# A change to a kernel

A Trainium2 kernel in Tile for eight cores. Each change is traced through the code before it is run; then its result is given, and at the end why.

## The inputs

From the reference program:

~~~python
D_MODEL = 1024
BATCH = 1
SEQ = 512
DEPTH = 1
ROPE_THETA = 10000.0
NORM_EPS = 1e-6
GN_EPS = 1e-5
RET_HEADS = 4
RET_DK = 64
RET_DV = 128
RET_CHUNK = 128
NSA_HEADS = 8
NSA_KV_HEADS = 2
NSA_DK = 64
NSA_GROUP = NSA_HEADS // NSA_KV_HEADS
CMP_BLOCK = 32
CMP_STRIDE = 16
CMP_HID = 256
SLC_BLOCK = 64
SLC_TOPK = 16
SLC_LOCAL = 2
WINDOW = 512
NSA_QBLOCK = 128
SEL_BIG = 1e9
NEG = -1e30
D_RET = RET_HEADS * RET_DV
D_NSA = NSA_HEADS * NSA_DK
D_MIX = D_RET + D_NSA
RET_QK = RET_HEADS * RET_DK
NSA_KV = NSA_KV_HEADS * NSA_DK
NSA_GATES = 3 * NSA_HEADS
SPLITS = [RET_QK, RET_QK, D_RET, D_RET, D_NSA] + [NSA_KV] * 6 + [NSA_GATES]
IN_COLS = sum(SPLITS)
D_FF = 2816
CONV_WIDTH = 3
kernel_name = 'hybrid_retention_nsa_convffn_sandwich'
_drawn_inputs = setup_float32
def setup_float32(seed: int = 0) -> dict:
    key = jax.random.key(0)
    ks = jax.random.split(key, 20)
    L = DEPTH
    def nrm(k, shape, scale):
        return jax.random.normal(k, shape, jnp.float32) * scale
    def gain(k, shape):
        return 1.0 + 0.02 * jax.random.normal(k, shape, jnp.float32)
    return {
        'x': nrm(ks[0], (BATCH, SEQ, D_MODEL), 1.0),
        'norm_mix_pre': gain(ks[1], (L, D_MODEL)),
        'w_in': nrm(ks[2], (L, D_MODEL, IN_COLS), D_MODEL ** -0.5),
        'ret_gn_w': gain(ks[3], (L, D_RET)),
        'cmp_k_pos': nrm(ks[4], (L, CMP_BLOCK, NSA_DK), 0.02),
        'cmp_k_w1': nrm(ks[5], (L, CMP_BLOCK * NSA_DK, CMP_HID), (CMP_BLOCK * NSA_DK) ** -0.5),
        'cmp_k_w2': nrm(ks[6], (L, CMP_HID, NSA_DK), CMP_HID ** -0.5),
        'cmp_v_pos': nrm(ks[7], (L, CMP_BLOCK, NSA_DK), 0.02),
        'cmp_v_w1': nrm(ks[8], (L, CMP_BLOCK * NSA_DK, CMP_HID), (CMP_BLOCK * NSA_DK) ** -0.5),
        'cmp_v_w2': nrm(ks[9], (L, CMP_HID, NSA_DK), CMP_HID ** -0.5),
        'w_out': nrm(ks[10], (L, D_MIX, D_MODEL), D_MIX ** -0.5),
        'norm_mix_post': gain(ks[11], (L, D_MODEL)),
        'norm_ffn_pre': gain(ks[12], (L, D_MODEL)),
        'ffn_w_up': nrm(ks[13], (L, D_MODEL, 2 * D_FF), D_MODEL ** -0.5),
        'ffn_conv': nrm(ks[14], (L, CONV_WIDTH, 2 * D_FF), CONV_WIDTH ** -0.5),
        'ffn_w_down': nrm(ks[15], (L, D_FF, D_MODEL), D_FF ** -0.5),
        'norm_ffn_post': gain(ks[16], (L, D_MODEL)),
    }
def setup_float32(seed=0):
    import zlib
    import numpy as np
    out = dict(_drawn_inputs(seed))
    spreads = {}
    factors = {'ret_gn_w': 3.929,
     'cmp_k_pos': 64.0,
     'cmp_v_pos': 6.579,
     'norm_mix_post': 3.439,
     'norm_ffn_pre': 3.483,
     'norm_ffn_post': 17.482}
    for name, (base, spread) in spreads.items():
        noise = np.random.default_rng([zlib.crc32(name.encode()), seed]).standard_normal(out[name].shape)
        drawn = base * np.exp(spread * noise) if base else spread * noise
        out[name] = __import__('jax').numpy.asarray(drawn.astype(out[name].dtype))
    for name, factor in factors.items():
        out[name] = (out[name] * factor).astype(out[name].dtype)
    return out
def setup_inputs():
    return {k: jnp.asarray(v).astype(jnp.bfloat16) for k, v in setup_float32(0).items()}
~~~

## The kernel

This version passes the check below.

~~~python
from contextlib import ExitStack
import numpy as np
import ml_dtypes
import concourse.bass as bass
from concourse import mybir
from concourse.libnrt import PhysicalAddress, get_dma_mask_from_physical, logical_to_physical_core_id
BF = mybir.dt.bfloat16
F32 = mybir.dt.float32
AF = mybir.ActivationFunctionType
ALU = mybir.AluOpType
AX = mybir.AxisListType
ET = mybir.EngineType
GROUPS = [list(range(8))]
EPS = 1e-6
GN_EPS = 1e-5
NEG = -1e30
def input_shard_spec():
    r4 = ("core_b", "hbm")
    r8 = ("core_a", "core_b", "hbm")
    return {
        "cmp_k_w1": (None, r4, None),
        "cmp_v_w1": (None, r4, None),
        "cmp_k_pos": (None, r4, None),
        "cmp_v_pos": (None, r4, None),
        "ret_gn_w": (None, r8),
    }
def _bf(a):
    return np.ascontiguousarray(np.asarray(a, dtype=np.float32).astype(ml_dtypes.bfloat16))
def _tables():
    inv = 1.0 / (10000.0 ** (np.arange(0, 64, 2, dtype=np.float64) / 64))
    p = np.arange(128)
    t = np.arange(512)
    ang = inv[p % 32][:, None] * t[None, :]
    cs = np.stack([np.cos(ang), np.sin(ang)], 1)
    ret = np.zeros((4, 128, 2, 512))
    for h in range(4):
        lg = np.log(1.0 - 2.0 ** (-5.0 - h))
        f = np.exp(lg * (t - 256.0))
        ret[h, :64] = cs[:64] * f
        ret[h, 64:] = cs[64:] / f * 0.125
    rot = np.zeros((64, 64))
    for d in range(32):
        rot[d + 32, d] = -1.0
        rot[d, d + 32] = 1.0
    q = np.arange(128)
    c = {}
    m1 = np.where(q[None, :] <= q[:, None], 0.0, NEG)
    m01 = np.concatenate([m1, 0 * m1, m1], 1)
    tri = np.where(q[:, None] <= q[None, :], 1.0, 0.0)
    r2 = np.zeros((128, 128))
    r2[:64, :64] = rot
    r2[64:, 64:] = rot
    c["r2"] = r2
    idup = np.zeros((128, 128))
    idup[:64, :64] = np.eye(64)
    idup[:64, 64:] = np.eye(64)
    idup[64:] = idup[:64]
    c["idup"] = idup
    rdup = np.zeros((128, 128))
    rdup[:64, :64] = rot
    rdup[:64, 64:] = rot
    rdup[64:] = rdup[:64]
    c["rdup"] = rdup
    c["m01"] = m01
    c["tri"] = tri
    n = np.arange(32)
    ok = np.zeros((128, 4, 32))
    for i in range(4):
        ok[:, i, :] = ((16 * n + 31)[None, :] <= (128 * i + q)[:, None]) & (n < 31)[None, :]
    c["mc"] = np.where(ok > 0, 0.0, NEG).reshape(128, 128)
    c["ok"] = ok.reshape(128, 128)
    ce = 16 * n + 31
    ca = inv[p % 32][:, None] * ce[None, :]
    c["ccos"] = np.cos(ca)
    c["csin"] = np.sin(ca)
    names = list(c)
    offs, o = {}, 0
    for k in names:
        offs[k] = (o, c[k].shape[1])
        o += c[k].shape[1]
    return _bf(np.concatenate([c[k] for k in names], 1)), offs, _bf(cs.reshape(128, 1024)), _bf(ret.reshape(4, 128, 1024))
def kernel(tc, ins, outs):
    from concourse.masks import make_identity
    nc = tc.nc
    V, S, T, G = nc.vector, nc.scalar, nc.tensor, nc.gpsimd
    const_np, offs, cs_np, ret_np = _tables()
    const_d = nc.inline_tensor(const_np, name="tconst")
    cs_d = nc.inline_tensor(cs_np, name="tcs")
    ret_d = nc.inline_tensor(ret_np, name="tret")
    x = ins["x"][0]
    w_in = ins["w_in"][0].rearrange("(k p) c -> p k c", p=128)
    w_out = ins["w_out"][0]
    w_up = ins["ffn_w_up"][0].rearrange("(k p) c -> p k c", p=128)
    w_dn = ins["ffn_w_down"][0]
    out = outs[0][0]
    with (
        tc.sbuf_pool(name="sb", bufs=1) as sb,
        tc.sbuf_pool(name="wk", bufs=2) as wk,
        tc.tile_pool(name="ps", bufs=1, space=bass.MemoryType.PSUM) as ps,
        tc.manual_schedule(engines={ET.PE, ET.Activation, ET.DVE, ET.Pool, ET.SP}),
        ExitStack() as es,
    ):
        def mm(dt=F32, shape=(128, 512)):
            return ps.tile(list(shape), dt, name="mm", tag="mm", bufs=4)
        def tpb(shape=(128, 1024)):
            return ps.tile(list(shape), BF, name="tp", tag="tp", bufs=2)
        def ob(shape=(128, 512)):
            return ps.tile(list(shape), F32, name="ob", tag="ob", bufs=2)
        hall = sb.tile([128, 8, 124], BF, name="hall")
        stall = sb.tile([128, 8, 24], F32, name="stall")
        rcvR = sb.tile([128, 8, 64], BF, name="rcvR")
        rcvN = sb.tile([128, 8, 64], BF, name="rcvN")
        h2x = [sb.tile([128, 8, 2, 64], BF, name=f"h2a{q}") for q in range(1, 4)]
        h2y = [sb.tile([128, 8, 64], BF, name=f"h2b{hf}") for hf in range(2)]
        rcvF = sb.tile([128, 3, 8, 64], BF, name="rcvF")
        cc = es.enter_context(tc.collective(
            replica_groups=GROUPS, sems=12,
            shared_outs=[hall[:], stall[:], rcvR[:], rcvN[:], *[h[:] for h in h2y + h2x], rcvF[:]],
        ))
        sems = list(cc.sems)
        def gather(dst, src):
            sem = sems.pop()
            cc.wait_inc(sem, cc.remote_dma_broadcast_einops(dst, src, remote_sem=sem, repeat="R p f -> S p R f"),
                        acquire=[dst])
        def a2a(snd, rcv):
            sem = sems.pop()
            cc.wait_inc(sem, cc.remote_dma_broadcast_einops(rcv, snd, remote_sem=sem, rearrange="R p S f -> S p R f"),
                        acquire=[rcv])
        x_sb = [sb.tile([128, 2, 1024], BF, name=f"x_sb{h}", tag=f"f{h}") for h in range(2)]
        for i in range(4):
            nc.sync.dma_start(out=x_sb[i // 2][:, i % 2], in_=x[128 * i:128 * (i + 1), :])
        nw = sb.tile([8, 128], BF, name="nw")
        S.dma_start(out=nw[:], in_=ins["norm_mix_pre"][0].rearrange("(k p) -> k p", p=128))
        posw = sb.tile([8, 128], BF, name="posw")
        S.dma_start(out=posw[:, 0:64], in_=ins["cmp_k_pos"][0])
        S.dma_start(out=posw[:, 64:128], in_=ins["cmp_v_pos"][0])
        dmy = sb.tile([128, 2], F32, name="dmy")
        epst = sb.tile([128, 1], F32, name="epst")
        V.memset(epst[:], EPS)
        S.activation(dmy[:, 0:1], epst[:], AF.Abs_reciprocal_sqrt)
        zt = sb.tile([128, 512], BF, name="zt")
        V.memset(zt[:], 0.0)
        pv = V.partition_id()
        gp = G.partition_id()
        n0 = V.snap((pv // 2) % 2)
        l0 = V.snap((pv % 2) * 8)
        s1 = V.snap(1 - n0)
        p1 = V.snap(pv % 2)
        r2_ = V.snap((pv // 2) * 2)
        lt = T.snap((T.partition_id() % 2) * 8)
        ga = G.snap((gp // 4) * 4)
        gb_ = G.snap((gp // 4) * 4 + 2)
        ident = sb.tile([128, 128], BF, name="ident")
        make_identity(nc, ident[:])
        gepst = sb.tile([128, 1], F32, name="gepst")
        V.memset(gepst[:], GN_EPS)
        one = sb.tile([128, 128], BF, name="one")
        V.memset(one[:], 1.0)
        cst = sb.tile([128, const_np.shape[1]], BF, name="cst")
        def C(nm, rows=128):
            o, n = offs[nm]
            return cst[0:rows, o:o + n]
        pid = nc.sync.partition_id()
        g = pid // 4
        b = (pid // 2) % 2
        p = pid % 2
        rh = pid // 2
        h0 = g * 4 + p * 2 + b
        h1 = g * 4 + p * 2 + 1 - b
        fc = nc.s_assert_within(pid * 384 - ((pid + 1) // 8) * 256, 0, 2432)
        wq = sb.tile([128, 8, 128], BF, name="wq")
        wkk = sb.tile([128, 8, 64], BF, name="wkk")
        wr = sb.tile([128, 8, 128], BF, name="wr")
        wc = sb.tile([128, 8, 128], BF, name="wc")
        wt = sb.tile([128, 8, 195], BF, name="wt")
        wg = sb.tile([128, 8, 24], BF, name="wg")
        def wload(dst, off, n=64):
            nc.sync.dma_start(out=dst, in_=w_in[:, :, bass.ds(off, n)])
        wload(wkk[:], b * 256 + g * 64 + 2304)
        wload(wq[:, :, 0:64], h0 * 64 + 1536)
        wload(wq[:, :, 64:128], h1 * 64 + 1536)
        cs = sb.tile([128, 2, 512], BF, name="cs")
        nc.sync.dma_start(out=cs[:], in_=cs_d[:, :].rearrange("p (a t) -> p a t", a=2))
        ncut = offs["tri"][0]
        nc.sync.dma_start(out=cst[:, 0:ncut], in_=const_d[:, 0:ncut])
        wload(wc[:, :, 0:64], g * 64 + 2048)
        wload(wc[:, :, 64:128], g * 64 + 2176)
        w1 = sb.tile([128, 8, 256], BF, name="w1")
        nc.sync.dma_start(out=w1[0:64], in_=ins["cmp_k_w1"][0].rearrange("(l d) h -> d l h", d=64))
        nc.sync.dma_start(out=w1[64:128], in_=ins["cmp_v_w1"][0].rearrange("(l d) h -> d l h", d=64))
        nc.sync.dma_start(out=cst[:, ncut:], in_=const_d[:, ncut:])
        rcs = sb.tile([128, 2, 512], BF, name="rcs")
        nc.sync.dma_start(
            out=rcs[:], in_=ret_d[bass.ds(rh, 1), :, :].rearrange("o p (a t) -> p (o a) t", a=2)
        )
        wload(wr[:, :, 0:64], rh * 64)
        wload(wr[:, :, 64:128], rh * 64 + 256)
        wload(wg[:], 2816, 24)
        wload(wt[:, :, 0:64], b * 256 + g * 64 + 2432)
        wload(wt[:, :, 64:128], pid * 64 + 512)
        wload(wt[:, :, 131:195], pid * 64 + 1024)
        w2 = sb.tile([128, 2, 2, 64], BF, name="w2")
        nc.sync.dma_start(out=w2[:, 0], in_=ins["cmp_k_w2"][0].rearrange("(m p) c -> p m c", p=128))
        nc.sync.dma_start(out=w2[:, 1], in_=ins["cmp_v_w2"][0].rearrange("(m p) c -> p m c", p=128))
        gn = sb.tile([128, 64], BF, name="gn")
        nc.sync.dma_start(out=gn[:], in_=ins["ret_gn_w"][0:1, :].to_broadcast([128, 64]))
        cw = sb.tile([3, 2, 384], BF, name="cw")
        xo = sb.tile([128, 512], BF, name="xo")
        wb = sb.tile([128, 2, 512], BF, name="wb")
        nf = sb.tile([8, 128], BF, name="nf")
        def late_loads():
            nc.sync.dma_start(
                out=cw[:],
                in_=ins["ffn_conv"][0].rearrange("w (s c) -> w s c", s=2)[:, :, bass.ds(fc, 384)],
            )
            nc.sync.dma_start(out=nf[:], in_=ins["norm_ffn_pre"][0].rearrange("(k p) -> k p", p=128))
            for hf in range(2):
                nc.sync.dma_start(out=xo[64 * hf:64 * hf + 64], in_=x[bass.ds(pid * 64, 64), 512 * hf:512 * hf + 512])
                wbv = wb[64 * hf:64 * hf + 64]
                if hf:
                    wuload(1, 0, None)
                for j, nm in enumerate(("norm_mix_post", "norm_ffn_post")):
                    nc.sync.dma_start(
                        out=wbv[:, j], in_=ins[nm][0:1, 512 * hf:512 * hf + 512].to_broadcast([64, 512]),
                    )
        def warm(n):
            wm = mm()
            for _ in range(n):
                T.matmul(wm[:], zt[:, 0:128], zt[:], start=True, stop=True)
        warm(3)
        nwp = mm(BF, (128, 1024))
        nwT = sb.tile([128, 8], F32, name="nwT")
        ss = sb.tile([128, 4], F32, name="ss")
        hT = sb.tile([128, 8, 512], BF, name="hT", tag="h8")
        def sumsq(i, e):
            junk = wk.tile([128, 1024], BF, name="junk", tag="cv0")
            if e is S:
                S.activation(junk[:], x_sb[i // 2][:, i % 2], AF.Square, accum_out=ss[:, i:i + 1])
            else:
                e.scalar_tensor_tensor(
                    out=junk[:], in0=x_sb[i // 2][:, i % 2], scalar=1.0, in1=x_sb[i // 2][:, i % 2],
                    op0=ALU.mult, op1=ALU.mult, accum_out=ss[:, i:i + 1],
                )
        sumsq(0, V)
        sumsq(1, S)
        y2 = sb.tile([128, 4, 2, 64], BF, name="y2")
        G.memset(y2[:], 0.0)
        rs = sb.tile([128, 4], F32, name="rs")
        dg = sb.tile([128, 4, 128], BF, name="dg")
        def rsdg(h):
            hs = slice(2 * h, 2 * h + 2)
            S.activation(rs[:, hs], ss[:, hs], AF.Abs_reciprocal_sqrt, bias=epst[:], scale=1.0 / 1024)
            G.tensor_tensor(out=dg[:, hs], in0=ident[:].unsqueeze(1).to_broadcast([128, 2, 128]),
                            in1=rs[:, hs].unsqueeze(2).to_broadcast([128, 2, 128]), op=ALU.mult)
        rsdg(0)
        sumsq(2, S)
        sumsq(3, S)
        rsdg(1)
        blk2 = sb.tile([128, 128], F32, name="blk2")
        for hf in range(2):
            r = slice(64 * hf, 64 * hf + 64)
            G.tensor_scalar(out=blk2[r].rearrange("p (a q) -> p a q", a=2),
                            in0=ident[r, r].unsqueeze(1).to_broadcast([64, 2, 64]), scalar1=1.0 / 1024, scalar2=None, op0=ALU.mult)
        for h in range(2):
            tps = [tpb(), tpb()] if h == 0 else [mm(BF, (128, 1024)) for _ in range(3)]
            tvs = [tp[:].rearrange("p (k t) -> p k t", k=4) for tp in tps]
            src = [tvs[2][:, k - 6] if h == 1 and k > 5 else tvs[k // 4][:, k % 4] for k in range(8)]
            for i in (2 * h, 2 * h + 1):
                for k in range(8):
                    T.transpose(src[k][:, 128 * (i - 2 * h):128 * (i - 2 * h + 1)],
                                x_sb[h][:, i % 2, 128 * k:128 * (k + 1)], ident[:])
                if i == 0:
                    T.transpose(nwp[:, 0:8], nw[:], ident[0:8, 0:8])
                    V.tensor_copy(nwT[:], nwp[:, 0:8])
            for k in range(8):
                dst = hT[:, k, 256 * h:256 * h + 256]
                if h == 0 or k < 6:
                    V.tensor_scalar(out=dst, in0=src[k], scalar1=nwT[:, k:k + 1], scalar2=None, op0=ALU.mult)
                else:
                    S.activation(dst, src[k], AF.Copy, scale=nwT[:, k:k + 1])
        def proj(w, n, pt=None, ks=range(8)):
            pt = mm() if pt is None else pt
            for k in ks:
                T.matmul(pt[0:n, :], w[:, k, :], hT[:, k, :], start=(k == 0), stop=(k == 7))
            return pt
        hT16 = hT[:].rearrange("p k (n l) -> p k n l", l=16)
        def cproj(pt, ks):
            for k in ks:
                T.matmul(pt[:, 0:256].rearrange("p (n l) -> p n l", l=8), wc[:, k, :], hT16[:, k, :, bass.ds(lt, 8)],
                         start=(k == 0), stop=(k == 7))
        def xcopy(pt, n):
            xb = wk.tile([128, 512], BF, name="xb", tag="xb")
            S.copy(xb[0:n], pt[0:n, :])
            return xb
        def ropeab(xb, n, tab):
            ab = wk.tile([128, 2, 512], BF, name="ab", tag="cv1")
            V.tensor_mul(ab[0:n, 0], xb[0:n], tab[0:n, 0])
            V.tensor_mul(ab[0:n, 1], xb[0:n], tab[0:n, 1])
            return ab
        vNR = sb.tile([128, 4, 128], BF, name="vNR")
        vN = vNR[:, :, 0:64]
        vR = vNR[:, :, 64:128]
        gr = sb.tile([128, 4, 67], F32, name="gr")
        gth = sb.tile([128, 4, 67], F32, name="gth")
        sg = sb.tile([128, 4, 64], F32, name="sg")
        gg = (pv // 4) * 4 + (pv % 2) * 2
        gb = (pv // 2) % 2
        def gatecols():
            goffs = [(gb + 1) * 8 + gg + gb, (gb + 1) * 8 + gg + 1 - gb, gg + gb]
            for j, go in enumerate(goffs):
                V.tensor_copy(wt[:, :, 128 + j:129 + j], wg[:, :, bass.ds(V.snap(go), 1)])
        def tokproj(h, pt=None, only=None):
            pt = mm() if pt is None else pt
            pw = pt[:, 0:390].rearrange("p (i c) -> p i c", i=2)
            for ii in range(2) if only is None else (only,):
                i = 2 * h + ii
                for k in range(8):
                    T.matmul(pw[:, ii], hT[:, k, 128 * i:128 * i + 128], wt[:, k, :], start=(k == 0), stop=(k == 7))
            return pw
        def tokevac(h, pw):
            sl = slice(2 * h, 2 * h + 2)
            rsl = rs[:, sl].unsqueeze(2)
            V.tensor_mul(gr[:, sl], pw[:, :, 128:195], rsl.to_broadcast([128, 2, 67]))
            V.tensor_mul(vNR[:, sl], pw[:, :, 0:128], rsl.to_broadcast([128, 2, 128]))
        def tokgate(h):
            sl = slice(2 * h, 2 * h + 2)
            S.activation(gth[:, sl], gr[:, sl], AF.Tanh, scale=0.5)
            V.scalar_tensor_tensor(out=sg[:, sl], in0=gth[:, sl, 3:67], scalar=1.0, in1=gr[:, sl, 3:67],
                                   op0=ALU.add, op1=ALU.mult)
        negm = sb.tile([128, 4, 2], F32, name="negm")
        rsum = sb.tile([128, 4, 2], F32, name="rsum")
        sviews, pbs, pTs = {}, {}, {}
        def scores01():
            scs = [ob(), ob()]
            for h in range(2):
                T.matmul(scs[h][:, 0:384], ident[:], C("m01"), start=True, stop=False, skip_group_check=True)
            for i, o in ((0, 0), (1, 128)):
                for h in range(2):
                    hs = slice(64 * h, 64 * h + 64)
                    T.matmul(scs[h][:, o:o + 128 * i + 128], qT[hs, 128 * i:128 * i + 128], kT[hs, 0:128 * i + 128],
                             start=False, stop=True, skip_group_check=True)
            sviews[0] = [scs[h][:, 0:128] for h in range(2)]
            sviews[1] = [scs[h][:, 128:384] for h in range(2)]
        def scores(i):
            L = 128 * (i + 1)
            scs = [mm(), mm()] if i == 2 else [ob(), ob()]
            for h in range(2):
                hs = slice(64 * h, 64 * h + 64)
                T.matmul(scs[h][:, 0:L], qT[hs, 128 * i:L], kT[hs, 0:L], start=True, stop=False, skip_group_check=True)
            for h in range(2):
                T.matmul(scs[h][:, 128 * i:L], ident[:], C("m01")[:, 0:128], start=False, stop=True, skip_group_check=True)
            sviews[i] = [scs[h][:, 0:L] for h in range(2)]
        def smax(i):
            for h in range(2):
                V.tensor_reduce(out=negm[:, i, h:h + 1], in_=sviews[i][h], axis=AX.X, op=ALU.max, negate=True)
        def sexp(i):
            pb = sb.tile([128, 2, 128 * (i + 1)], BF, name=f"pb{i}")
            pbs[i] = pb
            for h in range(2):
                S.activation(pb[:, h], sviews[i][h], AF.Exp, bias=negm[:, i, h:h + 1], accum_out=rsum[:, i, h:h + 1])
        def ptrans(i):
            L = 128 * (i + 1)
            tp = tpb()
            tv = tp[:, 0:2 * L].rearrange("p (h k) -> p h k", h=2)
            for h in range(2):
                for j in range(i + 1):
                    T.transpose(tv[:, h, 128 * j:128 * j + 128], pbs[i][:, h, 128 * j:128 * j + 128], ident[:])
            pT = sb.tile([128, 2, L], BF, name=f"pT{i}")
            pTs[i] = pT
            if i < 3:
                V.tensor_copy(pT[:], tv)
            return lambda e, h: (e.copy if e is S else e.tensor_copy)(pT[:, h], tv[:, h])
        def pvmm(i):
            for h in range(2):
                for j in range(i + 1):
                    T.matmul(oN[h][:, i], pTs[i][:, h, 128 * j:128 * j + 128], vN[:, j], start=(j == 0), stop=(j == i))
        def combine(s_, n):
            pm = mm()
            T.matmul(pm[:, 0:n], blk2[:], s_, start=True, stop=True)
            return pm
        def rsqrt(src, nm, bias=True):
            sd = sb.tile([128, 1], F32, name=f"sd{nm}")
            S.activation(sd[:], src, AF.Abs_reciprocal_sqrt, bias=epst[:] if bias else 0.0)
            return sd
        ppos = tpb((128, 8))
        T.transpose(ppos[:], posw[:], ident[0:8, 0:8])
        posT = sb.tile([128, 8], BF, name="posT")
        qT = sb.tile([128, 512], BF, name="qT")
        kT = sb.tile([128, 512], BF, name="kT")
        pk_ = mm()
        rp = mm()
        for _ in range(4):
            T.matmul(rp[:], zt[:, 0:128], zt[:], start=True, stop=True)
        for k in range(8):
            o = 64 * (k % 2)
            T.matmul(pk_[o:o + 64, :], wkk[:, k, :], hT[:, k, :], start=(k < 2), stop=(k >= 6))
            if k == 4:
                T.matmul(rp[:], one[:], dg[:].rearrange("p i t -> p (i t)"), start=True, stop=True)
        rbc = sb.tile([128, 512], BF, name="rbc")
        V.tensor_copy(posT[:], ppos[:])
        V.tensor_copy(rbc[:], rp[:])
        csr = sb.tile([128, 2, 512], BF, name="csr")
        V.tensor_mul(csr[:], cs[:], rbc[:].unsqueeze(1).to_broadcast([128, 2, 512]))
        xbk = xcopy(pk_, 128)
        S.activation(dmy[:, 1:2], epst[:], AF.Exp)
        abk = ropeab(xbk, 128, csr)
        rcr = sb.tile([128, 2, 512], BF, name="rcr")
        G.tensor_tensor(out=rcr[:], in0=rcs[:], in1=rbc[:].unsqueeze(1).to_broadcast([128, 2, 512]), op=ALU.mult)
        pq = proj(wq, 128)
        pc_ = mm()
        cproj(pc_, range(2))
        pr = mm()
        T.matmul(pr[:], C("idup"), abk[:, 0], start=True, stop=False)
        T.matmul(pr[:], C("rdup"), abk[:, 1], start=False, stop=True)
        xbq = xcopy(pq, 128)
        S.copy(kT[:], pr[:])
        abq = ropeab(xbq, 128, csr)
        cproj(pc_, range(2, 8))
        pr = mm()
        T.matmul(pr[:], ident[:], abq[:, 0], start=True, stop=False)
        T.matmul(pr[:], C("r2"), abq[:, 1], start=False, stop=True)
        S.activation(qT[:], pr[:], AF.Copy, scale=0.125)
        kvc = sb.tile([128, 32, 8], BF, name="kvc")
        V.tensor_mul(kvc[:], pc_[:, 0:256].rearrange("p (n l) -> p n l", l=8),
                     rbc[:].rearrange("p (n l) -> p n l", l=16)[:, :, bass.ds(l0, 8)])
        blk = sb.tile([128, 8, 31], BF, name="blk")
        V.tensor_tensor(
            out=blk[:].rearrange("p l n -> p n l"),
            in0=kvc[:, bass.ds(n0, 31), :],
            in1=posT[:].unsqueeze(1).to_broadcast([128, 31, 8]), op=ALU.add,
        )
        hk = ps.tile([128, 512], F32, name="hk", tag="tp", bufs=2)
        hv = ps.tile([128, 512], F32, name="hv", tag="tp", bufs=2)
        for m in range(2):
            for l in range(8):
                T.matmul(hk[:, 31 * m:31 * m + 31], w1[0:64, l, 128 * m:128 * m + 128], blk[0:64, l, :],
                         start=(l == 0), stop=(l == 7))
                T.matmul(hv[:, 31 * m:31 * m + 31], w1[64:128, l, 128 * m:128 * m + 128], blk[64:128, l, :],
                         start=(l == 0), stop=(l == 7))
        hpart = sb.tile([128, 124], BF, name="hpart")
        S.copy(hpart[:, 0:62], hk[:, 0:62])
        S.copy(hpart[:, 62:124], hv[:, 0:62])
        gather(hall[:], hpart[:])
        scores01()
        smax(0)
        prr = proj(wr, 128, ks=range(3))
        sexp(0)
        smax(1)
        sexp(1)
        scores(2)
        proj(wr, 128, prr, range(3, 8))
        gatecols()
        smax(2)
        sexp(2)
        xbr = xcopy(prr, 128)
        wo = sb.tile([128, 8, 1024], BF, name="wo")
        G.tensor_copy(wo[0:1, 0:8:4, 0:1], hpart[0:1, 0:1].unsqueeze(1).to_broadcast([1, 2, 1]))
        for q in range(2):
            nc.sync.dma_start(out=wo[:, 4 * q:4 * q + 4], in_=w_out[512 * q:512 * q + 512, :].rearrange("(k p) c -> p k c", p=128))
        wu = sb.tile([128, 8, 2, 384], BF, name="wu")
        def wuload(hf, s, src):
            if src is not None:
                G.tensor_copy(wu[0:1, 4 * hf:4 * hf + 1, s, 0:1], src)
            nc.sync.dma_start(
                out=wu[:, 4 * hf:4 * hf + 4, s],
                in_=w_up[:, 4 * hf:4 * hf + 4, bass.ds(fc + 2816 * s, 384)],
            )
        for s in range(2):
            wuload(0, s, None)
        late_loads()
        wd = sb.tile([128, 22, 1024], BF, name="wd")
        w_dt = w_dn.rearrange("(t p) c -> p t c", p=128)
        waves = (2, 0, 1)
        senders = (8, 7, 7)
        def dtile(u, R):
            return 3 * R + waves[u] if R < 7 else 21
        def wdload(u, q, src):
            ts = [dtile(u, R) for R in (2 * q, 2 * q + 1) if R < senders[u]]
            sl = slice(ts[0], ts[-1] + 1, ts[1] - ts[0] if len(ts) > 1 else 1)
            G.tensor_copy(wd[0:1, ts[0]:ts[0] + 1, 0:1], src)
            nc.sync.dma_start(out=wd[:, sl], in_=w_dt[:, sl])
        ptrans(0)
        scores(3)
        smax(3)
        sexp(3)
        abr = ropeab(xbr, 128, rcr)
        pw0 = tokproj(0)
        ptrans(1)
        pr = mm()
        T.matmul(pr[:], ident[:], abr[:, 0], start=True, stop=False)
        T.matmul(pr[:], C("r2"), abr[:, 1], start=False, stop=True)
        hx = sb.tile([128, 4, 31], F32, name="hx")
        hxv = hx[:].rearrange("p a n -> p (a n)")
        h2s = sb.tile([128, 2, 124], F32, name="h2s")
        G.tensor_tensor(out=h2s[:], in0=hall[:, bass.ds(ga, 2), :], in1=hall[:, bass.ds(gb_, 2), :], op=ALU.add)
        G.tensor_tensor(out=hxv, in0=h2s[:, 0], in1=h2s[:, 1], op=ALU.add)
        hu = sb.tile([128, 4, 31], F32, name="hu")
        hid = sb.tile([128, 4, 32], BF, name="hid")
        G.memset(hid[:], 0.0)
        G.tensor_tensor(out=hu[:], in0=hx[:], in1=hx[:], op=ALU.mult)
        G.tensor_scalar(out=hu[:], in0=hu[:], scalar1=0.044715, scalar2=1.0, op0=ALU.mult, op1=ALU.add)
        G.tensor_tensor(out=hu[:], in0=hu[:], in1=hx[:], op=ALU.mult)
        S.activation(hu[:], hu[:], AF.Tanh, scale=0.7978845608028654)
        rqT = sb.tile([64, 512], BF, name="rqT")
        rkT = sb.tile([64, 512], BF, name="rkT")
        S.copy(rkT[:], pr[64:128, :])
        S.copy(rqT[:], pr[0:64, :])
        V.scalar_tensor_tensor(out=hid[:, :, 0:31], in0=hu[:], scalar=1.0, in1=hx[:], op0=ALU.add, op1=ALU.mult)
        tokevac(0, pw0)
        tokgate(0)
        pw1 = mm()
        tokproj(1, pw1, 0)
        cb = mm()
        pk, pv_, pk2 = cb[0:64, 0:32], cb[0:32, 32:96], cb[0:64, 96:128]
        psc = cb[:, 128:256]
        for m in range(2):
            T.matmul(pk, w2[:, 0, m, :], hid[:, m, :], start=(m == 0), stop=(m == 1))
        for m in range(2):
            T.matmul(pv_, hid[:, 2 + m, :], w2[:, 1, m, :], start=(m == 0), stop=(m == 1))
        kab = sb.tile([64, 2, 32], BF, name="kab")
        V.tensor_mul(kab[:, 0], pk, C("ccos", 64))
        V.tensor_mul(kab[:, 1], pk, C("csin", 64))
        vc = sb.tile([32, 64], BF, name="vc")
        S.activation(vc[:], pv_, AF.Copy, scale=0.5)
        pw1 = tokproj(1, pw1, 1)
        ptrans(2)
        T.matmul(pk2, ident[0:64, 0:64], kab[:, 0], start=True, stop=False)
        T.matmul(pk2, C("r2", 64)[:, 0:64], kab[:, 1], start=False, stop=True)
        kcT = sb.tile([64, 32], BF, name="kcT")
        S.activation(kcT[:], pk2, AF.Copy, scale=0.5)
        oNC = ob()
        oN = [None, oNC[:, 0:256].rearrange("p (i d) -> p i d", i=4)]
        oC = oNC[:, 256:512].rearrange("p (i d) -> p i d", i=4)
        oRb = ob()
        oR = oRb[:, 0:256].rearrange("p (i d) -> p i d", i=4)
        tokevac(1, pw1)
        pd = mm()
        for i in range(4):
            T.matmul(pd[:, 128 * i:128 * i + 128], rkT[:, 128 * i:128 * i + 128], rqT[:, 128 * i:128 * i + 128],
                     start=True, stop=True)
        pa = mm()
        T.matmul(pa[:, 0:384], rkT[:, 0:128], rqT[:, 128:512], start=True, stop=True)
        pscv = psc.rearrange("p (i n) -> p i n", i=4)
        T.matmul(psc, ident[:], C("mc"), start=True, stop=False, skip_group_check=True)
        for i in range(4):
            T.matmul(pscv[:, i], qT[0:64, 128 * i:128 * i + 128], kcT[:], start=False, stop=True, skip_group_check=True)
        pt3copy = ptrans(3)
        cm = sb.tile([128, 4], F32, name="cm")
        V.tensor_reduce(out=cm[:], in_=pscv, axis=AX.X, op=ALU.max)
        cx = sb.tile([128, 4, 32], F32, name="cx")
        V.tensor_tensor(out=cx[:], in0=pscv, in1=cm[:].unsqueeze(2).to_broadcast([128, 4, 32]), op=ALU.subtract)
        ao = sb.tile([128, 6, 128], BF, name="ao")
        S.copy(ao[:, 0:3], pa[:, 0:384].rearrange("p (i k) -> p i k", i=3))
        ce = sb.tile([128, 4, 32], BF, name="ce")
        S.activation(ce[:], cx[:], AF.Exp)
        ad = sb.tile([128, 4, 128], BF, name="ad")
        V.tensor_mul(ad[:], pd[:].rearrange("p (i k) -> p i k", i=4), C("tri").unsqueeze(1).to_broadcast([128, 4, 128]))
        V.tensor_mul(ce[:], ce[:], C("ok").rearrange("p (i n) -> p i n", i=4))
        tokgate(1)
        gat = sb.tile([128, 4, 3], F32, name="gat")
        G.tensor_scalar(out=gat[:], in0=gth[:, :, 0:3], scalar1=0.5, scalar2=0.5, op0=ALU.mult, op1=ALU.add)
        coef = sb.tile([128, 4, 2], F32, name="coef")
        V.reciprocal(coef[:], rsum[:])
        G.tensor_tensor(out=coef[:], in0=coef[:], in1=gat[:, :, 0:2], op=ALU.mult)
        gnf = sb.tile([128, 64], F32, name="gnf")
        G.tensor_scalar(out=gnf[:], in0=gn[:], scalar1=-0.5, scalar2=None, op0=ALU.mult)
        sgn = sb.tile([128, 4, 64], F32, name="sgn")
        G.tensor_tensor(out=sgn[:], in0=sg[:], in1=gnf[:].unsqueeze(1).to_broadcast([128, 4, 64]), op=ALU.mult)
        csum = sb.tile([128, 4], F32, name="csum")
        V.tensor_reduce(out=csum[:], in_=ce[:], axis=AX.X, op=ALU.add)
        pt3copy(V, 0)
        pc = mm()
        T.matmul(pc[:, 0:256], rkT[:, 128:256], rqT[:, 256:512], start=True, stop=True)
        T.matmul(pc[:, 256:384], rkT[:, 256:384], rqT[:, 384:512], start=True, stop=True)
        S.copy(ao[:, 3:6], pc[:, 0:384].rearrange("p (i k) -> p i k", i=3))
        pt3copy(S, 1)
        oN[0] = mm()[:, 0:256].rearrange("p (i d) -> p i d", i=4)
        pvmm(0)
        pvmm(1)
        pvmm(2)
        tp = tpb((32, 512))
        for i in range(4):
            T.transpose(tp[:, 128 * i:128 * i + 128], ce[:, i], ident[:])
        pcT = sb.tile([32, 512], BF, name="pcT")
        V.tensor_scalar(out=csum[:], in0=csum[:], scalar1=1e-30, scalar2=None, op0=ALU.max)
        V.tensor_copy(pcT[:], tp[:])
        V.reciprocal(csum[:], csum[:])
        aidx = {(0, 1): 0, (0, 2): 1, (0, 3): 2, (1, 2): 3, (1, 3): 4, (2, 3): 5}
        for i in range(4):
            for j in range(i):
                T.matmul(oR[:, i], ao[:, aidx[(j, i)]], vR[:, j], start=(j == 0), stop=False)
            T.matmul(oR[:, i], ad[:, i], vR[:, i], start=(i == 0), stop=True)
        st = sb.tile([128, 4, 6], F32, name="st")
        for i in range(4):
            V.bn_stats(out=st[:, i], in_=oR[:, i])
        V.tensor_mul(csum[:], csum[:], gat[:, :, 2])
        gather(stall[:], st[:].rearrange("p i s -> p (i s)"))
        wuload(1, 1, st[0:1, 0, 0:1].unsqueeze(1))
        y0 = sb.tile([128, 4, 64], F32, name="y0")
        def y0mul(i):
            S.activation(y0[:, i], oN[0][:, i], AF.Copy, scale=coef[:, i, 0:1])
        pvmm(3)
        for i in range(4):
            T.matmul(oC[:, i], pcT[:, 128 * i:128 * i + 128], vc[:], start=True, stop=True)
        for i in range(4):
            y0mul(i)
        S.activation(dmy[:, 0:1], epst[:], AF.Abs_reciprocal_sqrt)
        bc = lambda c: c.unsqueeze(2).to_broadcast([128, 4, 64])
        y1 = sb.tile([128, 4, 2, 64], BF, name="y1")
        yc = sb.tile([128, 4, 64], F32, name="yc")
        osg = sb.tile([128, 4, 64], F32, name="osg")
        V.tensor_mul(osg[:], oR, sgn[:])
        V.tensor_mul(y1[:, :, bass.ds(s1, 1), :].rearrange("p i o d -> p i (o d)"), oN[1], bc(coef[:, :, 1]))
        V.tensor_mul(yc[:], oC, bc(csum[:]))
        V.tensor_add(y1[:, :, bass.ds(n0, 1), :].rearrange("p i o d -> p i (o d)"), yc[:], y0[:])
        tp = tpb((128, 32))
        cwT = sb.tile([128, 6, 3], F32, name="cwT")
        tpv = tp[:, 0:24].rearrange("p (j w) -> p j w", j=6)
        nfp = tp[:, 24:32]
        nfT = sb.tile([128, 2, 4], F32, name="nfT")
        for q in range(6):
            T.transpose(tpv[:, q, 0:3], cw[:, q // 3, 128 * (q % 3):128 * (q % 3) + 128], ident[0:3, 0:3])
        T.transpose(nfp, nf[:], ident[0:8, 0:8])
        warm(3)
        yT = sb.tile([128, 2, 8, 64], BF, name="yT")
        tp = tpb((128, 512))
        for i in range(4):
            T.transpose(tp[:, 128 * i:128 * i + 128], y1[:, i].rearrange("p h d -> p (h d)"), ident[:])
        mv = sb.tile([128, 4, 2], F32, name="mv")
        for i in range(4):
            V.bn_aggr(out=mv[:, i], in_=stall[:, bass.ds(r2_, 2), 6 * i:6 * i + 6])
        grs = sb.tile([128, 4], F32, name="grs")
        S.activation(grs[:], mv[:, :, 1], AF.Abs_reciprocal_sqrt, bias=gepst[:])
        S.copy(yT[:, 0].rearrange("p s t -> p (s t)"), tp[:])
        a2a(yT[:, 0], rcvN[:])
        warm(5)
        yr = sb.tile([128, 4, 64], F32, name="yr")
        for i in range(4):
            V.scalar_tensor_tensor(out=yr[:, i], in0=sgn[:, i], scalar=mv[:, i, 0:1], in1=osg[:, i],
                                   op0=ALU.mult, op1=ALU.subtract)
        for h in range(2):
            hs = slice(2 * h, 2 * h + 2)
            V.tensor_mul(y2[:, hs, bass.ds(p1, 1), :].rearrange("p i o d -> p i (o d)"), yr[:, hs],
                         grs[:, hs].unsqueeze(2).to_broadcast([128, 2, 64]))
            tp = mm(BF, (128, 1024))
            for i in range(2):
                T.transpose(tp[:, 128 * i:128 * i + 128], y2[:, 2 * h + i].rearrange("p h d -> p (h d)"), ident[:])
            dst = yT[:, 1, 4 * h:4 * h + 4].rearrange("p s t -> p (s t)")
            if h == 0:
                S.copy(dst, tp[:, 0:256])
            else:
                V.tensor_copy(dst, tp[:, 0:256])
        a2a(yT[:, 1], rcvR[:])
        V.tensor_copy(cwT[:], tpv[:, :, 0:3])
        V.tensor_copy(nfT[:].rearrange("p h k -> p (h k)"), nfp)
        sx = sb.tile([128, 1], F32, name="sx")
        jx = wk.tile([128, 512], BF, name="jx", tag="xb")
        S.activation(jx[:], xo[:], AF.Square, accum_out=sx[:])
        warm(1)
        for j, q in ((0, 0), (0, 1), (0, 2)):
            wdload(j, q, yT[0:1, 1, 0:1, 0:1])
        def zero2():
            rr = [ob(), ob()]
            for r_ in rr:
                T.matmul(r_[:, 0:256], zt[:, 0:128], zt[:, 0:256], start=True, stop=False, skip_group_check=True)
            return rr
        def rowmm(rr, lhsT, w, stop):
            for c in range(2):
                for hf in range(2):
                    o = 512 * hf + 256 * c
                    T.matmul(rr[c][64 * hf:64 * hf + 64, 0:256], lhsT, w[:, o:o + 256],
                             start=False, stop=stop, skip_group_check=True)
        res = zero2()
        ysum = sb.tile([128, 4, 64], BF, name="ysum")
        rn = rcvN[:].rearrange("p (g b q) t -> p g b q t", g=2, b=2)
        V.tensor_add(ysum[:].rearrange("p (g q) t -> p g q t", g=2), rn[:, :, 0], rn[:, :, 1])
        for k in range(4):
            rowmm(res, ysum[:, k], wo[:, 4 + k], False)
        rsumT = sb.tile([128, 4, 64], BF, name="rsumT")
        rr2 = rcvR[:].rearrange("p (k o) t -> p k o t", o=2)
        V.tensor_add(rsumT[:], rr2[:, :, 0], rr2[:, :, 1])
        for k in range(4):
            rowmm(res, rsumT[:, k], wo[:, k], k == 3)
        pmx = combine(sx[:], 1)
        warm(3)
        s3 = sb.tile([128, 4], F32, name="s3")
        sq = wk.tile([128, 512], BF, name="sq", tag="xb")
        mw = sb.tile([128, 512], F32, name="mw")
        for c in range(2):
            cl, cr = slice(256 * c, 256 * c + 256), slice(256 - 256 * c, 512 - 256 * c)
            S.activation(sq[:, cl], res[c][:, 0:256], AF.Square, accum_out=s3[:, c:c + 1])
            V.tensor_mul(mw[:, cr], res[1 - c][:, 0:256], wb[:, 0, cr])
        sq = wk.tile([128, 512], BF, name="sq", tag="xb")
        S.activation(sq[:], mw[:], AF.Square, accum_out=s3[:, 2:3])
        m3 = sb.tile([128, 1], F32, name="m3")
        jx = wk.tile([128, 512], BF, name="jx", tag="xb")
        V.scalar_tensor_tensor(out=jx[:], in0=mw[:], scalar=2.0, in1=xo[:], op0=ALU.mult, op1=ALU.mult,
                               accum_out=s3[:, 3:4])
        V.tensor_scalar(out=m3[:], in0=pmx[:, 0:1], scalar1=EPS, scalar2=None, op0=ALU.add)
        pmb = mm()
        pma = mm()
        for c in range(2):
            T.matmul(pma[:, 0:1], blk2[:], s3[:, c:c + 1], start=(c == 0), stop=(c == 1))
        ra = sb.tile([128, 1], F32, name="ra")
        S.activation(ra[:], pma[:, 0:1], AF.Abs_reciprocal_sqrt, bias=epst[:])
        T.matmul(pmb[:, 0:2], blk2[:], s3[:, 2:4], start=True, stop=True)
        warm(3)
        z = sb.tile([128, 512], BF, name="z")
        t3 = sb.tile([128, 1], F32, name="t3")
        def zhalf(a):
            V.scalar_tensor_tensor(out=z[:, a:a + 256], in0=mw[:, a:a + 256], scalar=ra[:], in1=xo[:, a:a + 256],
                                   op0=ALU.mult, op1=ALU.add)
        zhalf(0)
        V.tensor_scalar(out=t3[:], in0=pmb[:, 0:1], scalar1=ra[:], scalar2=pmb[:, 1:2], op0=ALU.mult, op1=ALU.add)
        zhalf(256)
        rb = sb.tile([128, 1], F32, name="rb")
        S.activation(rb[:], t3[:], AF.Abs_reciprocal_sqrt, bias=m3[:], scale=ra[:])
        dgb = sb.tile([128, 128], BF, name="dgb")
        V.tensor_scalar(out=dgb[:], in0=ident[:], scalar1=rb[:], scalar2=None, op0=ALU.mult)
        S.activation(dmy[:, 1:2], epst[:], AF.Gelu_apprx_tanh)
        phs = [mm(), mm()]
        h2 = sb.tile([128, 4, 128], BF, name="h2")
        for k in range(4):
            ksl = slice(128 * k, 128 * k + 128)
            T.matmul(phs[k // 2][:, 128 * (k % 2):128 * (k % 2) + 128], z[:, ksl], dgb[:], start=True, stop=True)
        for hf in range(2):
            hs = slice(64 * hf, 64 * hf + 64)
            V.tensor_scalar(out=h2[:, 0, hs], in0=phs[0][:, hs], scalar1=nfT[:, hf, 0:1], scalar2=None, op0=ALU.mult)
            gather(h2y[hf][:], h2[:, 0, hs])
        for k in range(1, 4):
            V.tensor_mul(h2[:, k].rearrange("p (h t) -> p h t", h=2),
                         phs[k // 2][:, 128 * (k % 2):128 * (k % 2) + 128].rearrange("p (h t) -> p h t", h=2),
                         nfT[:, :, k:k + 1].to_broadcast([128, 2, 64]))
            gather(h2x[k - 1][:].rearrange("p r m t -> p r (m t)"), h2[:, k])
        def h2v(q, hf):
            return h2y[hf][:] if q == 0 else h2x[q - 1][:, :, hf, :]
        x2 = sb.tile([128, 512], F32, name="x2")
        V.scalar_tensor_tensor(out=x2[:], in0=mw[:], scalar=ra[:], in1=xo[:], op0=ALU.mult, op1=ALU.add)
        warm(5)
        for j, q in ((0, 3), (1, 0), (1, 1), (1, 2)):
            wdload(j, q, h2[0:1, 3:4, 0:1])
        aT = sb.tile([128, 3, 8, 64], BF, name="aT")
        res2 = zero2()
        def up_mm(pu, j, s, q, hfs=(0, 1)):
            for hf in hfs:
                T.matmul(pu[:, :].rearrange("p (r t) -> p r t", r=8), wu[:, 4 * hf + q, s, 128 * waves[j]:128 * waves[j] + 128],
                         h2v(q, hf), start=(q == 0 and hf == 0), stop=(q == 3 and hf == 1))
        def conv(j, s, pu):
            tap = lambda w_: cwT[:, 3 * s + waves[j], w_:w_ + 1]
            if s == 1:
                cv = wk.tile([128, 512], BF, name="cvv", tag="cv1")
                t1 = wk.tile([128, 512], BF, name="t1", tag="xb")
                t0 = wk.tile([128, 512], BF, name="t0", tag="xb")
                S.activation(cv[:], pu[:, :], AF.Copy, scale=tap(2))
                S.activation(t1[:, 1:512], pu[:, 0:511], AF.Copy, scale=tap(1))
                S.activation(t0[:, 2:512], pu[:, 0:510], AF.Copy, scale=tap(0))
                V.tensor_add(cv[:, 1:512], cv[:, 1:512], t1[:, 1:512])
                V.tensor_add(cv[:, 2:512], cv[:, 2:512], t0[:, 2:512])
                return cv
            cv = wk.tile([128, 512], F32, name="cv0", tag="cv0")
            S.activation(cv[:], pu[:, :], AF.Copy, scale=tap(2))
            V.scalar_tensor_tensor(out=cv[:, 1:512], in0=pu[:, 0:511], scalar=tap(1),
                                   in1=cv[:, 1:512], op0=ALU.mult, op1=ALU.add)
            V.scalar_tensor_tensor(out=cv[:, 2:512], in0=pu[:, 0:510], scalar=tap(0),
                                   in1=cv[:, 2:512], op0=ALU.mult, op1=ALU.add)
            return cv
        def gelu(j, cv):
            ge = wk.tile([128, 512], BF, name="ge", tag="ge")
            S.activation(ge[:], cv[:], AF.Gelu_apprx_tanh)
            return ge
        def tail(j, cg):
            tap = lambda w_: cwT[:, 3 + waves[j], w_:w_ + 1]
            av = aT[:, j].rearrange("p s t -> p (s t)")
            cv = wk.tile([128, 512], BF, name="cvv", tag="cv1")
            t1 = wk.tile([128, 512], BF, name="t1", tag="xb")
            t0 = wk.tile([128, 512], BF, name="t0", tag="xb")
            vs = []
            for c in range(2):
                pu = mm()
                vs.append(pu)
                for q in range(4):
                    for hf in range(2):
                        T.matmul(pu[:, 0:256].rearrange("p (r t) -> p r t", r=4), wu[:, 4 * hf + q, 1, 128 * waves[j]:128 * waves[j] + 128],
                                 h2v(q, hf)[:, 4 * c:4 * c + 4, :], start=(q == 0 and hf == 0), stop=(q == 3 and hf == 1))
            A, B = slice(0, 256), slice(256, 512)
            def scaled(dst, c, d):
                e_ = min(256, 512 - 256 * c - d)
                S.activation(dst[:, 256 * c + d:256 * c + d + e_], vs[c][:, 0:e_], AF.Copy, scale=tap(2 - d))
            def add(lo, hi, t_):
                V.tensor_add(cv[:, lo:hi], cv[:, lo:hi], t_[:, lo:hi])
            scaled(cv, 0, 0)
            scaled(t1, 0, 1)
            scaled(t0, 0, 2)
            scaled(cv, 1, 0)
            ge = gelu(j, cg)
            add(1, 257, t1)
            add(2, 258, t0)
            V.scalar_tensor_tensor(out=cv[:, 257:512], in0=vs[1][:, 0:255], scalar=tap(1),
                                   in1=cv[:, 257:512], op0=ALU.mult, op1=ALU.add)
            scaled(t0, 1, 2)
            V.tensor_mul(av[:, A], ge[:, A], cv[:, A])
            add(258, 512, t0)
            V.tensor_mul(av[:, B], ge[:, B], cv[:, B])
        def up(j):
            pus = [mm(), mm()] if j < 2 else [mm()]
            if j == 0:
                for hf in range(2):
                    for s in range(2):
                        up_mm(pus[s], j, s, 0, (hf,))
                for q in range(1, 4):
                    for s in range(2):
                        up_mm(pus[s], j, s, q)
            else:
                for s in range(len(pus)):
                    for q in range(4):
                        up_mm(pus[s], j, s, q)
            if j < 2:
                cg, cv = [conv(j, s, pus[s]) for s in range(2)]
                ge = gelu(j, cg)
                V.tensor_mul(aT[:, j].rearrange("p s t -> p (s t)"), ge[:], cv[:])
            else:
                tail(j, conv(j, 0, pus[0]))
            a2a(aT[:, j], rcvF[:, j])
            for t_, q in {0: ((1, 3), (2, 0), (2, 3)), 1: ((2, 1), (2, 2)), 2: ()}[j]:
                wdload(t_, q, aT[0:1, j, 0:1, 0:1])
        fa = [sb.tile([128, 4, 512], BF, name=f"fa{d}", tag=f"f{d}") for d in range(2)]
        for d in range(2):
            G.memset(fa[d][:], 0.0)
        def down(j):
            for R in range(senders[j]):
                rowmm(res2, rcvF[:, j, R], wd[:, dtile(j, R)], j == 2 and R == senders[j] - 1)
        up(0)
        up(1)
        up(2)
        down(0)
        down(1)
        S.activation(dmy[:, 0:1], epst[:], AF.Abs_reciprocal_sqrt)
        down(2)
        sc_ = sb.tile([128, 2], F32, name="sc_")
        sq = wk.tile([128, 512], BF, name="sq", tag="xb")
        fw = sb.tile([128, 512], F32, name="fw")
        for c in range(2):
            S.activation(sq[:, 256 * c:256 * c + 256], res2[c][:, 0:256], AF.Square, accum_out=sc_[:, c:c + 1])
        for c in range(2):
            V.tensor_mul(fw[:, 256 * c:256 * c + 256], res2[c][:, 0:256], wb[:, 1, 256 * c:256 * c + 256])
        pm = mm()
        for c in range(2):
            T.matmul(pm[:, 0:1], blk2[:], sc_[:, c:c + 1], start=(c == 0), stop=(c == 1))
        rc = rsqrt(pm[:, 0:1], "c")
        fo = [sb.tile([128, 256], BF, name=f"fo{c}") for c in range(2)]
        for c in range(2):
            cl = slice(256 * c, 256 * c + 256)
            V.scalar_tensor_tensor(out=fo[c][:], in0=fw[:, cl], scalar=rc[:], in1=x2[:, cl], op0=ALU.mult, op1=ALU.add)
        es.close()
        def phys(k, node):
            return logical_to_physical_core_id(k, node)
        fh = [[fa[d][:, :, 256 * c:256 * c + 256] for d in range(2)] for c in range(2)]
        with tc.collective(replica_groups=GROUPS, shared_outs=[f[:] for f in fa], sems=4) as cf:
            rv = list(cf.sems)
            for arm in tc.SwitchCoreId([ET.Pool], n=128):
                me = arm.logical % 8
                base = arm.logical - me
                ps = [phys(base + r, arm.node_id_4) for r in range(8)]
                assert ps[me] == arm.pa.phys
                to = PhysicalAddress.from_phys(ps[0])
                masks = [get_dma_mask_from_physical(q_, ps[0]) for q_ in ps]
                for c in range(2):
                    cf.remote_dma(fh[c][me // 4][:, me % 4], fo[c][:], remote_sem=rv[2 * c + me // 4],
                                  pid=to.pnc, routing_id=to.rid, dma_engine_mask=masks[me])
                if me == 0:
                    for d in range(2):
                        for c in range(2):
                            cf.wait_inc(rv[2 * c + d], sum(m_.bit_count() for m_ in masks[4 * d:4 * d + 4]), acquire=[fh[c][d]])
        outv = out.rearrange("(r t) c -> t r c", t=64)
        for d, hf, a, b_ in ((0, 0, 0, 256), (0, 1, 0, 256), (0, 0, 256, 512), (0, 1, 256, 512), (1, 0, 0, 512), (1, 1, 0, 512)):
            nc.sync.dma_start(out=outv[:, 4 * d:4 * d + 4, 512 * hf + a:512 * hf + b_],
                              in_=fa[d][64 * hf:64 * hf + 64, :, a:b_])
~~~

## The check

Each version is built for the chip and then run in the instruction-level simulator with its race detector on. The run must end, and the outputs must be finite and agree with the reference within bounds. A version can fail by a data race, a semaphore race, a deadlock, NaN or inf, wrong values, a read of memory that it has not written, or a refusal by the build. The simulator fills memory that was never written with NaN and refuses most reads of bytes that still belong to an earlier tile. Tile gives a tile its slot at its first write; tiles of one tag take their slots in the order in which the code first writes them, while other ready work may be reordered; a deadlock over slots is found when the kernel is built. The race detector takes semaphore waits and drains, with what follows from them, as order. Queue order serves between TensorE's matmuls and transposes, except in the row-tile case below; on another engine it does not order a compute instruction's write after an earlier compute instruction's read, whatever the distance. It also counts as data races, when nothing orders them, two engines on one PSUM bank and 32-partition quadrant, reads included; two matmuls from different row tiles of one tiling mode into one bank and quadrant; and two Pool instructions in which different Q7 cores both read or both write the same 16 partitions, the cores being counted from each operand's start partition. A wait on an engine's compute instruction covers its earlier compute instructions. Most reads of SBUF or PSUM bytes last written under another tensor's name are refused, padding included.

## Change 1, to the kernel above

~~~diff
--- before.py
+++ after.py
@@ -823,9 +823,6 @@
             a2a(aT[:, j], rcvF[:, j])
             for t_, q in {0: ((1, 3), (2, 0), (2, 3)), 1: ((2, 1), (2, 2)), 2: ()}[j]:
                 wdload(t_, q, aT[0:1, j, 0:1, 0:1])
-        fa = [sb.tile([128, 4, 512], BF, name=f"fa{d}", tag=f"f{d}") for d in range(2)]
-        for d in range(2):
-            G.memset(fa[d][:], 0.0)
         def down(j):
             for R in range(senders[j]):
                 rowmm(res2, rcvF[:, j, R], wd[:, dtile(j, R)], j == 2 and R == senders[j] - 1)
@@ -854,8 +851,9 @@
         es.close()
         def phys(k, node):
             return logical_to_physical_core_id(k, node)
-        fh = [[fa[d][:, :, 256 * c:256 * c + 256] for d in range(2)] for c in range(2)]
-        with tc.collective(replica_groups=GROUPS, shared_outs=[f[:] for f in fa], sems=4) as cf:
+        fb = [nc.dram_tensor(f"fb{d}", (256, 1024), BF) for d in range(2)]
+        fv = [f[:, :].rearrange("t (h c) -> h t c", h=2) for f in fb]
+        with tc.collective(replica_groups=GROUPS, shared_outs=[f[:, :] for f in fb], sems=4) as cf:
             rv = list(cf.sems)
             for arm in tc.SwitchCoreId([ET.Pool], n=128):
                 me = arm.logical % 8
@@ -865,13 +863,18 @@
                 to = PhysicalAddress.from_phys(ps[0])
                 masks = [get_dma_mask_from_physical(q_, ps[0]) for q_ in ps]
                 for c in range(2):
-                    cf.remote_dma(fh[c][me // 4][:, me % 4], fo[c][:], remote_sem=rv[2 * c + me // 4],
+                    cf.remote_dma(fv[me // 4][:, 64 * (me % 4):64 * (me % 4) + 64, 256 * c:256 * c + 256], fo[c][:],
+                                  remote_sem=rv[2 * c + me // 4],
                                   pid=to.pnc, routing_id=to.rid, dma_engine_mask=masks[me])
                 if me == 0:
                     for d in range(2):
                         for c in range(2):
-                            cf.wait_inc(rv[2 * c + d], sum(m_.bit_count() for m_ in masks[4 * d:4 * d + 4]), acquire=[fh[c][d]])
-        outv = out.rearrange("(r t) c -> t r c", t=64)
-        for d, hf, a, b_ in ((0, 0, 0, 256), (0, 1, 0, 256), (0, 0, 256, 512), (0, 1, 256, 512), (1, 0, 0, 512), (1, 1, 0, 512)):
-            nc.sync.dma_start(out=outv[:, 4 * d:4 * d + 4, 512 * hf + a:512 * hf + b_],
-                              in_=fa[d][64 * hf:64 * hf + 64, :, a:b_])
+                            cf.wait_inc(rv[2 * c + d], sum(m_.bit_count() for m_ in masks[4 * d:4 * d + 4]),
+                                        acquire=[fv[d][:, :, 256 * c:256 * c + 256]])
+        outv = out.rearrange("t (h c) -> t h c", h=2)
+        with tc.If(pid == 0):
+            for d in range(2):
+                for c in range(2):
+                    cl = slice(256 * c, 256 * c + 256)
+                    nc.sync.dma_start(out=outv[256 * d:256 * d + 256, :, cl],
+                                      in_=fb[d][:, :].rearrange("t (h c) -> t h c", h=2)[:, :, cl])
~~~

### Trace

1. The diff, hunk by hunk.
 - Hunk 1 removes the tiles `fa[0]` and `fa[1]` (SBUF, `[128, 4, 512]` BF, tags `f0` and `f1`) and their two Pool memsets.
 - Hunk 2 removes the views `fh`. It adds two raw DRAM tensors `fb0` and `fb1` of (256, 1024) BF and the views `fv[d]` of shape (2, 256, 512), and passes `fb` as `shared_outs`. `sems=4` stays.
 - Hunk 3 changes the destination of `cf.remote_dma` from `[128, 256]` of SBUF to `fv[me // 4][:, 64 * (me % 4):64 * (me % 4) + 64, 256 * c:256 * c + 256]`. Source, semaphore, `pid`, `routing_id` and mask stay.
 - It also changes the `acquire` views and replaces six SBUF-to-DRAM copies on every core by four DRAM-to-DRAM copies under `tc.If(pid == 0)`.

2. Removed tiles. Tags `f0` and `f1` were shared with `x_sb[0]` and `x_sb[1]`. After the change only `x_sb` uses them, so no slot wait can arise, and SBUF use does not grow. The memsets were the only Pool compute work on `fa`, and no other line reads `fa` once the last copies are replaced. Closed.

3. Index map of the new destination. `f[:, :].rearrange("t (h c) -> h t c", h=2)` sends `fv[d][h, t, c]` to `fb[d][t, 512*h + c]`.
 - me = 0, c = 0: rows 0 to 63, columns 0 to 255 and 512 to 767 of `fb0`.
 - me = 3, c = 1: rows 192 to 255, columns 256 to 511 and 768 to 1023 of `fb0`.
 - me = 7, c = 1: `fv[1]`, rows 192 to 255, the same columns of `fb1`.
 - Partition `64*h + t` of `fo[c]` holds token `64*me + t`, output columns `512*h + 256*c` onward, as `xo` and `wb` are loaded. In flat order (h, t, c) this matches the destination. The eight senders and two values of c cover every byte of `fb` once, so values and bounds are right if the DMA walks both sides flat.

4. Are the two sides of the remote DMA legal together? The source `fo[c][:]` is `[128, 256]` and the destination is (2, 64, 256). Both hold 32768 elements, but the ranks and shapes differ.
 - The destination cannot merge to one row dimension: h steps 512 elements and t steps 1024, so `(h t)` has no single stride.
 - The source cannot safely be given the other form in SBUF: the Trainium skill's DMA page warns that an SBUF-side pattern whose non-leading dim steps whole partitions mis-addresses. The code keeps dim 0 as 128 partitions, which avoids that trap and leaves the shape mismatch.
 - The new output copies have matching shapes: `outv[256 * d:256 * d + 256, :, cl]` and its `fb` view are both (256, 2, 256). The printed lines do not show the builder's test, so this suspicion stays open.

5. Semaphore counts. Each sender names `rv[2 * c + me // 4]`, so `rv[0]` gets c = 0 from cores 0 to 3, `rv[1]` c = 0 from cores 4 to 7, `rv[2]` and `rv[3]` c = 1 likewise. The wait is for `sum(m_.bit_count() for m_ in masks[4 * d:4 * d + 4])`, one increment per engine in each mask.
 - Does the new shape change the increments? The DMA page states that the slowest non-size-1 dim of each side limits the engine count: this was 128 against 128 and is now 128 against 2, so the largest common divisor up to 16 is 2.
 - The same page states that on SWDGE all 16 engines post the +1 whatever the shape. The arm is on Pool, so a fixed count per mask is plausible. How `dma_engine_mask` divides a dim of 2 is not printed. If the mask must divide the outer dim, the build refuses it; otherwise the count holds.

6. Remote address. The old destination was a tile in SBUF, at the same address on every core, with `pid=to.pnc` and `routing_id=to.rid` choosing the core. The new destination is a DRAM tensor of the NEFF.
 - The DMA page states that entry 0 of the DGE table is the SBUF base and DRAM entries start at 1, so DRAM addresses come from a table rather than from a fixed offset in a core.
 - The hang page speaks of a remote DMA into HBM, so the hardware does such writes. Whether this call accepts a destination in DRAM that is a plain `nc.dram_tensor`, and how it would find core 0's copy, is not shown. This is the second open point, and again a matter for the build.

7. Order of write and read on core 0. `cf.wait_inc(...)` with `acquire=[fv[d][:, :, 256 * c:256 * c + 256]]` names exactly the bytes that `nc.sync.dma_start(... in_=fb[d]...)` reads, (256 rows × two 256-column runs). The old code ordered the SP copies after the Pool waits through the same mechanism on SBUF tiles. For raw DRAM the tracking is not printed, but the acquire names the same tensor, so a missing edge is not shown. The full count means the data has landed, as the DMA page requires before a dependent DMA. Source `fo[c]` has its producer on VectorE before the send, unchanged.

8. The conditional. `pid` is `nc.sync.partition_id()`, a value on SP, and only SP copies are inside. Cores 1 to 7 skip the copies, and on them `fb` is never read, so no unwritten read occurs. Those cores no longer write `out`; before, they wrote zeros from the memset `fa`. Zeros are not the reference, so the old pass shows that those outputs are not each compared with it. A sum over cores would now meet NaN, while taking core 0 alone would not. The printed lines do not settle which.

9. Output copies. Rows 0 to 255 for d = 0, 256 to 511 for d = 1, columns c then 512 + c: the four copies cover (512, 1024) once, and no two overlap. Runs are 512 bytes, with 256 rows as the outer dim. Closed.

10. Weighing. The data map, the waits and the removed memsets close on the printed lines. The riskiest access is the `cf.remote_dma` itself: a `[128, 256]` SBUF source against a (2, 64, 256) DRAM destination with an engine mask, addressed to another core by `pid` and `routing_id`. A refusal there comes at build time, before any run, and would be certain on every schedule. Next in rank comes NaN from the unwritten `out` of cores 1 to 7, which depends on how outputs are collected. The forecast is a refusal by the build, with a pass as the main alternative.

Verdict before the run: the build refuses it (chance of passing: 38 in 100).

### Result

The version passed the check.

## Why change 1 passed

A near version produced NaN or inf:

~~~text
concourse.bass_interp.WorkerFailure: Worker process crashed during simulation: 2 (exit code 1), 3 (exit code 1), 5 (exit code 1), 6 (exit code 1), 7 (exit code 1)
Worker 2 raised bass_rust.NonfiniteError: fb0 has 131072 nan elements, 100%
(The other workers' errors are in this exception's `raised`, and on stderr.)
~~~

From that version to this one:

~~~diff
--- before.py
+++ after.py
@@ -873,7 +873,8 @@
                                         acquire=[fv[d][:, :, 256 * c:256 * c + 256]])
         outv = out.rearrange("t (h c) -> t h c", h=2)
-        for d in range(2):
-            for c in range(2):
-                cl = slice(256 * c, 256 * c + 256)
-                nc.sync.dma_start(out=outv[256 * d:256 * d + 256, :, cl],
-                                  in_=fb[d][:, :].rearrange("t (h c) -> t h c", h=2)[:, :, cl])
+        with tc.If(pid == 0):
+            for d in range(2):
+                for c in range(2):
+                    cl = slice(256 * c, 256 * c + 256)
+                    nc.sync.dma_start(out=outv[256 * d:256 * d + 256, :, cl],
+                                      in_=fb[d][:, :].rearrange("t (h c) -> t h c", h=2)[:, :, cl])
~~~

The easiest place to break is the read of `fb` on the seven cores that receive nothing. Every arm sends to `ps[0]`, so `fb0` and `fb1` are filled only on core 0. The line that keeps this right is `with tc.If(pid == 0):`, with all four output copies inside it.

The near version ran the copies on every core. Its message names worker 2: `fb0 has 131072 nan elements, 100%`. One copy reads 256 × 2 × 256 = 131072 elements, so a whole copy source was unwritten. Workers 2, 3, 5, 6 and 7 are listed as crashed.

The old kernel read `fa` on every core too; `G.memset(fa[d][:], 0.0)` protected that read, and this change removes it.

On core 0 `cf.wait_inc` executes nothing itself; it declares the count for which later reads of the `acquire` bytes wait. Each `acquire=[fv[d][:, :, 256 * c:256 * c + 256]]` names exactly the bytes of one copy. The join pads the other arms' counts; fittingly, the near run failed by NaN and not by a hang.

The eight senders and two values of c cover both tensors once, and the pass shows the builder accepts the DRAM destination and the differing shapes.

On a chip. No chip run of this version is shown, and a pass in the simulator leaves that open.

The trace in hindsight. Step 10 went wrong. It made "A refusal there comes at build time" the forecast, though steps 4 and 6 had found no rule that refuses anything. Step 4 assumed that a `[128, 256]` source against a (2, 64, 256) destination might be refused. Step 4 itself had counted 32768 elements on both sides, and step 3 had shown that they run in the same flat (h, t, c) order. Step 6 doubted a DRAM destination, yet quoted the hang page's remote DMA into HBM; the collective also declares `shared_outs=[f[:, :] for f in fb]`.

Step 8 had the deciding fact, "`fb` is never read" on cores 1 to 7, but step 10 did not name `tc.If(pid == 0)` as the line that keeps the unwritten `fb` from being read. It ranked NaN from an unwritten `out` second; the passing run shows no such fault.

Step 7 was wrong to speak of "the Pool waits": `cf.wait_inc` puts no wait on Pool, and later accesses of the `acquire` bytes on that core wait for the count.

No step asked what the code after the switch waits for on cores whose arm announces no count. The join's padding settles that.

To carry over. When a gather to one core moves from zeroed tiles to DRAM that nothing clears, check which cores receive data and that every read of the buffer is confined to them; a differing shape with equal element count and order is not by itself a refusal.
